# A change to a kernel

A Trainium2 kernel in raw Bass. Each change is traced through the code before it is run; then its result is given, and at the end why.

## The inputs

From the reference program:

~~~python
D_MODEL = 1024
BATCH = 1
SEQ = 512
DEPTH = 2
N_MIXERS = 3
N_HEADS = 8
HEAD_DIM = 128
WIDTH = N_HEADS * HEAD_DIM
ROPE_THETA = 10000.0
NORM_EPS = 1e-6
Q_BLOCK = 128
MOBA_BLOCK = 256
MOBA_TOPK = 3
MOBA_Q_CHUNK = 8
DIFF_SUB_DIM = HEAD_DIM // 2
DIFF_LAMBDA_STD = 0.1
kernel_name = "hybrid_moba_fox_diffattn_gated"
_drawn_inputs = setup_inputs
def setup_inputs(seed: int = 0) -> dict:
    key = jax.random.key(seed)
    ks = jax.random.split(key, 20)
    na, nbl, nc = _layers_of(0), _layers_of(1), _layers_of(2)
    f32 = jnp.float32
    w_in_scale = D_MODEL ** -0.5
    w_out_scale = WIDTH ** -0.5
    def gain(k, shape):
        return 1.0 + 0.02 * jax.random.normal(k, shape, f32)
    return {
        "x": jax.random.normal(ks[0], (BATCH, SEQ, D_MODEL), f32),
        "norm_g": gain(ks[1], (DEPTH, D_MODEL)),
        "w_out": jax.random.normal(ks[2], (DEPTH, WIDTH, D_MODEL), f32) * w_out_scale,
        "a_w_in": jax.random.normal(ks[3], (na, D_MODEL, 4 * WIDTH), f32) * w_in_scale,
        "a_q_norm": gain(ks[4], (na, HEAD_DIM)),
        "a_k_norm": gain(ks[5], (na, HEAD_DIM)),
        "b_w_in": jax.random.normal(ks[6], (nbl, D_MODEL, 4 * WIDTH + N_HEADS), f32) * w_in_scale,
        "b_f_bias": jax.random.uniform(ks[7], (nbl, N_HEADS), f32, minval=1.0, maxval=4.0),
        "b_q_norm": gain(ks[8], (nbl, HEAD_DIM)),
        "b_k_norm": gain(ks[9], (nbl, HEAD_DIM)),
        "c_w_in": jax.random.normal(ks[10], (nc, D_MODEL, 4 * WIDTH), f32) * w_in_scale,
        "c_q_norm": gain(ks[11], (nc, DIFF_SUB_DIM)),
        "c_k_norm": gain(ks[12], (nc, DIFF_SUB_DIM)),
        "c_lambda_q1": DIFF_LAMBDA_STD * jax.random.normal(ks[13], (nc, DIFF_SUB_DIM), f32),
        "c_lambda_k1": DIFF_LAMBDA_STD * jax.random.normal(ks[14], (nc, DIFF_SUB_DIM), f32),
        "c_lambda_q2": DIFF_LAMBDA_STD * jax.random.normal(ks[15], (nc, DIFF_SUB_DIM), f32),
        "c_lambda_k2": DIFF_LAMBDA_STD * jax.random.normal(ks[16], (nc, DIFF_SUB_DIM), f32),
        "c_subln": gain(ks[17], (nc, HEAD_DIM)),
    }
def setup_inputs(seed=0):
    import zlib
    import numpy as np
    out = dict(_drawn_inputs(seed))
    spreads = {}
    factors = {'norm_g': 5.593, 'a_q_norm': 8.0, 'a_k_norm': 8.0, 'b_q_norm': 8.0, 'b_k_norm': 8.0}
    for name, (base, spread) in spreads.items():
        noise = np.random.default_rng([zlib.crc32(name.encode()), seed]).standard_normal(out[name].shape)
        drawn = base * np.exp(spread * noise) if base else spread * noise
        out[name] = __import__('jax').numpy.asarray(drawn.astype(out[name].dtype))
    for name, factor in factors.items():
        out[name] = (out[name] * factor).astype(out[name].dtype)
    return out
~~~

## The kernel

This version passes the check below. Parts that the changes do not touch are left out, as marked.

~~~python
from contextlib import ExitStack
import concourse.bass as bass
import concourse.mybir as mybir
P = 128
SEQ = 512
DM = 1024
HEADS = 8
LAYERS = 2
TILES = SEQ // P
KC = DM // P
CH = 4 * P
OUT_CHUNKS = DM // CH
JOBS = HEADS + OUT_CHUNKS
WARM_UPS = 2
RAW = 4
EPS = 1e-6
SCALE = float(P) ** -0.5
MASKED = -3.0e38
NO_MIN = 3.0e38
LO_ROW = 32
TRI = sum(P * (t + 1) for t in range(TILES))
F32 = mybir.dt.float32
F32R = mybir.dt.float32r
BF16 = mybir.dt.bfloat16
ALU = mybir.AluOpType
ACT = mybir.ActivationFunctionType
AX = mybir.AxisListType
S_AT = {3: (3, 0), 2: (4, 0), 1: (5, 0), 0: (5, 256)}
T_ORDER = (3, 2, 1, 0)
PT_AT = {0: (3, 0), 1: (4, 0), 2: (5, 0), 3: (5, 256)}
P_COL = {t: sum(P * (u + 1) for u in range(t)) for t in range(TILES)}
PT_COL = {j: sum(SEQ - P * i for i in range(j)) for j in range(TILES)}
PT_GROUPS = ((0,), (1,), (2, 3))
POOL_FIRST = {0: 1, 1: 1, 2: 2, 4: 2, 6: 2}
DVE_FIRST = (3, 5, 7)
QUAD = 32
QUADS = P // QUAD
def build_trunk(nc, x, norm_g, w_out, a_w_in, a_q_norm, a_k_norm, b_w_in, b_f_bias, b_q_norm,
                b_k_norm, rope_cos, rope_sin, out):
    with ExitStack() as ctx:
        def sb(name, shape, dt=F32):
            return ctx.enter_context(nc.sbuf_tensor(name, shape, dt))
        def sem(name):
            return ctx.enter_context(nc.semaphore(name))
# ... lines 45 to 50 left out
        with nc.sbuf_tensor("first_raw", [P, KC, CH], F32) as first_raw, \
             nc.sbuf_tensor("wf_raw", [P, KC, HEADS], F32) as wf_raw, \
             nc.sbuf_tensor("gains", [P, 2, P], F32) as gains, \
             nc.sbuf_tensor("xn_2", [P, DM], F32) as xn_2:
# ... lines 55 to 67 left out
        cos_t = sb("cos_t", [P, TILES, 2, P])
        sin_t = sb("sin_t", [P, TILES, 2, P])
        ident = sb("ident", [P, P])
        one = sb("one", [1, P])
        strip = sb("strip", [P, SEQ])
        junk = sb("junk", [P, 2, P], BF16)
        wf = sb("wf", [P, KC, LO_ROW + HEADS], F32R)
        fbias = sb("fbias", [HEADS, 1])
        ssx = sb("ssx", [P, TILES, 2])
        msx = sb("msx", [P, TILES])
        ssq = sb("ssq", [P, 2, 2])
        msq = sb("msq", [P, 2, 2])
        rstd = sb("rstd", [P, 2, 2])
        power = sb("power", [P, 2])
        eps = sb("eps", [P, 2])
        negmax = sb("negmax", [P, TILES])
        rowsum = sb("rowsum", [P, TILES])
        rinv = sb("rinv", [P, TILES])
        gate = sb("gate", [1, TILES])
        banks = ctx.enter_context(nc.psum_tensor("banks", [P, 8, SEQ], F32))
        Z_BANK, Y_BANK, QT_BANK = 2, 3, 6
        GAIN_BANKS = (2, 5)
        FORGET_BANK = 4
        x_in = [sem(f"x_in{t}") for t in range(TILES)]
        small_in = sem("small_in")
        tables_in = sem("tables_in")
        x_half = [sem(f"x_half{n}") for n in range(2)]
        gain_spread = sem("gain_spread")
        ones_row = sem("ones_row")
        gain_in = [sem(f"gain_in{n}") for n in range(LAYERS)]
# ... lines 98 to 119 left out
        msq_set = sem("msq_set")
        rstd_set = sem("rstd_set")
        rot_set = sem("rot_set")
        qkn_set = sem("qkn_set")
# ... lines 124 to 132 left out
        pThi_set = sem("pThi_set")
        pTlo_set = sem("pTlo_set")
# ... lines 135 to 141 left out
        gate_set = sem("gate_set")
# ... lines 143 to 151 left out
        block = ctx.enter_context(nc.Block())
        def wait(eng, s, n):
            if not isinstance(n, int) or n > 0:
                eng.wait_ge(s, n)
        def f32(ap):
            return ap.bitcast(F32)
        def bcast(ap, n):
            return ap.unsqueeze(1).broadcast_to([ap.shape[0], n, ap.shape[1]])
        def qkv_bank(layer, h, t):
            return (0, 1, 3, 4)[t] if layer == 0 and isinstance(h, int) and h == 0 else t % 2
        def raw_chunk(j, k):
            if isinstance(j, int) and j < 2:
                return first_raw[:, k, :] if j == 0 else (w_raw[:, k, :] if k < RAW else first_raw[:, k - RAW, :])
            return w_raw[:, k % RAW, :]
        def turn_bank(layer, t):
            return 3 if layer == 0 and t == 1 else QT_BANK
        def unit_bank(c, t):
            return QT_BANK if c == 0 and t == 3 else t
        out_parts = [(unit_bank(c, t), t, slice(c * CH, (c + 1) * CH)) for c in range(OUT_CHUNKS) for t in range(TILES)]
        bank, t, cols = out_parts.pop()
        out_parts += [(bank, t, slice(cols.start, cols.start + CH // 2)),
                      (QT_BANK, t, slice(cols.start + CH // 2, cols.stop))]
        sin_flat = sin_t[:, :, :, :].rearrange("p a b n -> p (a b n)")
        cos_flat = cos_t[:, :, :, :].rearrange("p a b n -> p (a b n)")
        f_lo, f_exp, ones = sin_flat[0:HEADS, 0:SEQ], sin_flat[0:HEADS, SEQ:], cos_flat[0:HEADS, SEQ:]
        f_all = rot[:, :, :, :].rearrange("p a b n -> p (a b n)")[0:HEADS, :]
        bias_of = {3: sin_flat[:, 0:4 * P], 2: sin_flat[:, 4 * P:7 * P], 1: cos_flat[:, 2 * P:4 * P], 0: sin_flat[:, 7 * P:]}
        c_row = cos_flat[:, SEQ:]
        c_rows = nc.dram_tensor("c_rows", (HEADS, SEQ), F32, kind="Internal").ap()
        def normed(layer, t):
            if layer == 0 and t == 2:
                return xn_2[:, :]
            if t == 0 or (layer == 1 and t % 2 == 0):
                return qkn[:, :, :, :].rearrange("p a b n -> p (a b n)")
            return probs[:, 0:DM]
        def heads_loop(eng, layer, first, period, last):
            first(layer)
            period(layer, 0, 0)
            with eng.Fori(0, HEADS // 2 - 1) as i:
                for s in range(2):
                    period(layer, 2 * i + 1 + s, 1 - s)
            last(layer)
        @block.sync
        def _(sp):
            w_in = (a_w_in, b_w_in)
            def load_job(layer, h, src_of, bias=False):
                j = JOBS * layer + h
                for k in range(KC):
                    sp.wait_ge(wlo_set, KC * j + k - RAW + 1)
                    load_chunk(w_raw[:, k % RAW, :], src_of(k), raw_in[k % RAW])
                    if bias and k == RAW:
                        load_c(h - 1)
            def load_chunk(dst, src, loaded):
                if len(src.shape) == 3:
                    dst = dst.rearrange("p (g n) -> p g n", n=P)
                sp.dma_start(dst, src).then_inc(loaded, 16)
            def load_first(ks):
                for k in ks:
                    load_chunk(first_raw[:, k, :], head_src(0, 0)(k), first_in[k])
            def head_src(layer, h):
                def src(k):
                    rows = w_in[layer][0, k * P:(k + 1) * P, 0:4 * DM].rearrange("p (g n) -> p g n", g=4)
                    return rows[:, :, bass.ds(h * P, P)]
                return src
            def out_src(layer, c):
                return lambda k: w_out[layer, k * P:(k + 1) * P, c * CH:(c + 1) * CH]
            def load_x(t):
                sp.dma_start(xs[:, t, :], x[0, t * P:(t + 1) * P, :]).then_inc(x_in[t], 16)
            def load_second():
                for k in range(RAW):
                    load_chunk(w_raw[:, k, :], head_src(0, 1)(k), raw_in[k])
                sp.wait_ge(wlo_set, 4)
                sp.wait_ge(wlo_odd, 1)
                for k in range(RAW, KC):
                    load_chunk(first_raw[:, k - RAW, :], head_src(0, 1)(k), first_in[k - RAW])
            def load_tables():
                for m in range(2):
                    sp.dma_start(gains[:, m, :], (a_q_norm, a_k_norm)[m][0].partition_broadcast(P)).then_inc(tables_in, 16)
                sp.dma_start(cos_t[:, :, 1, :], rope_cos.rearrange("(t p) n -> p t n", p=P)).then_inc(tables_in, 16)
                sp.dma_start(sin_t[:, :, 1, :], rope_sin.rearrange("(t p) n -> p t n", p=P)).then_inc(tables_in, 16)
            def load_forget():
                sp.dma_start(wf_raw[:, :, :], b_w_in[0, :, 4 * DM:].rearrange("(k p) n -> p k n", p=P)).then_inc(small_in, 16)
                sp.dma_start(fbias[:, :], b_f_bias[0].rearrange("(h o) -> h o", o=1)).then_inc(small_in, 16)
# ... lines 235 to 245 left out
            def load_c(h):
                wait(sp, bias_set, h)
                sp.dma_start(c_row, c_rows[bass.ds(h, 1), :].rearrange("o n -> (o n)").partition_broadcast(P)).then_inc(c_in, 16)
            for layer in range(LAYERS):
# ... lines 250 to 260 left out
                if layer + 1 < LAYERS:
                    sp.wait_ge(ylo_set, HEADS * (layer + 1))
                    sp.dma_start(gz[:, :, :].rearrange("p a n -> p (a n)"),
                                 norm_g[layer + 1].partition_broadcast(P)).then_inc(gain_in[layer + 1], 16)
                    sp.dma_start(cos_t[:, 0, 0, :], b_q_norm[0].partition_broadcast(P)).then_inc(qk_gain_in, 16)
                    sp.dma_start(cos_t[:, 0, 1, :], b_k_norm[0].partition_broadcast(P)).then_inc(qk_gain_in, 16)
            for n, (_, t, cols) in enumerate(out_parts):
                sp.wait_ge(x_added, TILES * OUT_CHUNKS * (LAYERS - 1) + n + 1)
                sp.dma_start(out[0, t * P:(t + 1) * P, cols], xs[:, t, cols]).then_inc(out_saved, 16)
            sp.wait_ge(out_saved, 16 * len(out_parts))
        @block.tensor
        def _(pe):
            def three(dst, pairs, first, last):
                n = len(pairs)
                for m, ((ah, al), (bh, bl)) in enumerate(pairs):
                    pe.matmul(dst, ah, bh, start=first and m == 0, stop=False)
                    pe.matmul(dst, ah, bl, start=False, stop=False)
                    mm = pe.matmul(dst, al, bh, start=False, stop=last and m == n - 1)
                return mm
            def warm_up():
                for _ in range(WARM_UPS):
                    pe.transpose(banks[:, Y_BANK, 0:P], ident[:, :], ident[:, :])
            def spread_gain():
                pe.wait_ge(ones_row, 1)
                pe.wait_ge(gain_in[0], 16)
                for half in range(2):
                    pe.matmul(banks[:, GAIN_BANKS[half], :], one[:, :], gz[0:1, half, :],
                              start=True, stop=True).then_inc(gain_spread, 1)
            def turn_hidden(layer, t):
                for half in range(2):
                    turn_half(layer, t, half)
            def turn_half(layer, t, half):
                n = TILES * layer + t
                buf = normed(layer, t)
                pe.wait_ge(xn_set, 2 * n + half + 1)
                wait(pe, hTlo_set, 2 * (n - 1 - (layer == 0 and t < 3)) + half + 1)
                for k in range(4):
                    c = half * 4 + k
                    mm = pe.transpose(banks[:, turn_bank(layer, t) + half, k * P:(k + 1) * P],
                                      buf[:, c * P:(c + 1) * P], ident[:, :])
                mm.then_inc(hT_turned, 1)
            def qkv_part(layer, h, slot, t, ks):
                for k in ks:
                    if isinstance(h, int) and h == 0 and k % 4 == 0:
                        pe.wait_ge(hTlo_set, 2 * (TILES * layer + t) + k // 4 + 1)
                    mm = three(banks[:, qkv_bank(layer, h, t), 0:3 * P],
                               [((hT_hi[:, k, t * P:(t + 1) * P], hT_lo[:, k, t * P:(t + 1) * P]),
                                 (w_hi[:, slot, k, 0:3 * P], w_lo[:, slot, k, 0:3 * P]))], k == 0, k == KC - 1)
                if k == KC - 1:
                    mm.then_inc(a_done, 1)
            def qkv(layer, h, slot, t):
                a = TILES * (HEADS * layer + h) + t
                wait(pe, qkn_set, a - 1)
                if isinstance(a, int) and a == TILES:
                    for k in range(KC):
                        first_w(1, k)
                        qkv_part(layer, h, slot, t, (k,))
                    return
                if t == 0:
                    pe.wait_ge(wlo_set, KC * (JOBS * layer + h + 1))
                qkv_part(layer, h, slot, t, range(KC))
            def first_w(j, k):
                if k in DVE_FIRST:
                    pe.wait_ge(wlo_odd, len(DVE_FIRST) * j + DVE_FIRST.index(k) + 1)
                else:
                    pe.wait_ge(wlo_set, KC * j + sum(by for n, by in POOL_FIRST.items() if n <= k))
            def zproj(layer, h, slot):
                g = HEADS * layer + h
                wait(pe, gate_set, g)
                mm = three(banks[:, Z_BANK, :],
                           [((w_hi[:, slot, k, 3 * P:], w_lo[:, slot, k, 3 * P:]),
                             (hT_hi[:, k, :], hT_lo[:, k, :])) for k in range(KC)], True, True)
                mm.then_inc(z_done, 1)
            def scores(layer, h, s):
                g = HEADS * layer + h
                pe.wait_ge(qkTlo_set, 2 * (g + 1))
                wait(pe, pTlo_set, 3 * g)
                wait(pe, y_gated, g)
                for t in T_ORDER:
                    bank, col = S_AT[t]
                    w = P * (t + 1)
                    dst = banks[:, bank, col:col + w]
                    rows = slice(t * P, (t + 1) * P)
                    qh, ql = qkT_hi[:, 0, rows], qkT_lo[:, 0, rows]
                    kh, kl = qkT_hi[:, 1, 0:w], qkT_lo[:, 1, 0:w]
                    pe.matmul(dst, qh, kh, start=True, stop=False)
                    pe.matmul(dst, qh, kl, start=False, stop=False)
                    mm = pe.matmul(dst, ql, kh, start=False, stop=True)
                    if t != 1:
                        mm.then_inc(s_done, 1)
            def turn_probs(layer, h):
                g = HEADS * layer + h
                pe.wait_ge(probs_set, TILES * (g + 1))
                for js in PT_GROUPS:
                    for j in js:
                        bank, col = PT_AT[j]
                        for t in range(j, TILES):
                            mm = pe.transpose(banks[:, bank, col + (t - j) * P:col + (t - j + 1) * P],
                                              probs[:, P_COL[t] + j * P:P_COL[t] + (j + 1) * P], ident[:, :])
                    mm.then_inc(p_turned, 1)
            def values(layer, h, s):
                g = HEADS * layer + h
                pe.wait_ge(pTlo_set, 3 * (g + 1))
                pe.wait_ge(vlo_set, TILES * (g + 1))
                parts = ((v_hi, pT_hi), (v_hi, pT_lo), (v_lo, pT_hi))
                work = [(0, *parts[0]), *((j, *ab) for j in range(1, TILES) for ab in parts),
                        (0, *parts[1]), (0, *parts[2])]
                for n, (j, a, b) in enumerate(work):
                    w = SEQ - j * P
                    mm = pe.matmul(banks[:, Y_BANK, j * P:SEQ], a[:, s, j, :], b[:, PT_COL[j]:PT_COL[j] + w],
                                   start=n == 0, stop=n == len(work) - 1)
                mm.then_inc(y_done, 1)
            def project(layer, c, t, ks, first, last):
                mm = three(banks[:, unit_bank(c, t), :],
                           [((yT_hi[:, k, t * P:(t + 1) * P], yT_lo[:, k, t * P:(t + 1) * P]),
                             (w_hi[:, c, k, :], w_lo[:, c, k, :])) for k in ks], first, last)
                if last:
                    mm.then_inc(o_done, 1)
            def project_part(bank, t, cols):
                w = slice(cols.start - CH, cols.stop - CH)
                mm = three(banks[:, bank, 0:w.stop - w.start],
                           [((yT_hi[:, k, t * P:(t + 1) * P], yT_lo[:, k, t * P:(t + 1) * P]),
                             (w_hi[:, 1, k, w], w_lo[:, 1, k, w])) for k in range(HEADS)], True, True)
                mm.then_inc(o_done, 1)
            def forget():
                pe.wait_ge(wf_split, 2)
                pe.wait_ge(hTlo_set, 2 * TILES * LAYERS)
                pe.wait_ge(pTlo_set, 3 * HEADS)
                for k in range(KC):
                    pe.matmul(banks[0:LO_ROW + HEADS, FORGET_BANK, :], wf[:, k, :], hT_hi[:, k, :], start=k == 0, stop=False)
                    mm = pe.matmul(banks[0:LO_ROW + HEADS, FORGET_BANK, :], wf[:, k, :], hT_lo[:, k, :],
                                   start=False, stop=k == KC - 1)
                mm.then_inc(f_done, 1)
# ... lines 394 to 425 left out
            def period(layer, h, s):
                qkv(layer, h + 1, 1 - s, 0)
                qkv(layer, h + 1, 1 - s, 1)
                scores(layer, h, s)
                qkv(layer, h + 1, 1 - s, 2)
                qkv(layer, h + 1, 1 - s, 3)
                turn_probs(layer, h)
                zproj(layer, h + 1, 1 - s)
                values(layer, h, s)
            def last(layer):
                g = HEADS * (layer + 1)
                u = TILES * OUT_CHUNKS * layer
                h = HEADS - 1
                pe.wait_ge(wlo_set, KC * (JOBS * layer + HEADS + 1))
                pe.wait_ge(ylo_set, g - 2)
                pe.wait_ge(qkn_set, TILES * g)
                project(layer, 0, 0, range(6), True, False)
                project(layer, 0, 1, range(2), True, False)
                scores(layer, h, 1)
                project(layer, 0, 1, range(2, 6), False, False)
                pe.wait_ge(ylo_set, g - 1)
                project(layer, 0, 0, [6], False, False)
                project(layer, 0, 1, [6], False, False)
                project(layer, 0, 3, range(5), True, False)
                turn_probs(layer, h)
                project(layer, 0, 3, range(5, 7), False, False)
                pe.wait_ge(gate_set, g)
                project(layer, 0, 2, range(3), True, False)
                values(layer, h, 1)
                project(layer, 0, 2, range(3, 7), False, False)
                pe.wait_ge(ylo_set, g)
                for t in range(TILES):
                    project(layer, 0, t, [h], False, True)
                pe.wait_ge(wlo_set, KC * (JOBS * layer + HEADS + 2))
                for t in range(TILES):
                    pe.wait_ge(x_added, u + 1 + t)
                    if layer + 1 == LAYERS and t == TILES - 1:
                        for part in out_parts[-2:]:
                            project_part(*part)
                    else:
                        project(layer, 1, t, range(HEADS), True, True)
                    if layer + 1 < LAYERS and t >= 1:
                        turn_hidden(layer + 1, t - 1)
# ... lines 469 to 471 left out
        def _(act):
            def split_w(layer, h, slot, ks):
                j = JOBS * layer + h
                for k in ks:
                    if k == 0:
                        if isinstance(h, int) and h < 2:
                            wait(act, o_done, TILES * (OUT_CHUNKS * (layer - 1) + h + 1))
                        else:
                            wait(act, z_done, HEADS * layer + h - 1)
                    raw = raw_chunk(j, k)
                    if isinstance(j, int) and j == 0:
                        act.wait_ge(first_in[k], 16)
                    elif isinstance(j, int) and j == 1:
                        act.wait_ge(first_in[k - RAW] if k >= RAW else raw_in[k], 32 if k >= RAW else 16)
                    else:
                        act.wait_ge(raw_in[k % RAW], 16 * (2 * (j - 1) + k // RAW))
                    act.activation(w_hi[:, slot, k, :], raw, ACT.Copy).then_inc(whi_set, 1)
            def square_x(layer, t):
                n = TILES * layer + t
                if layer == 0:
                    act.wait_ge(x_in[t], 16)
                else:
                    act.wait_ge(x_added, TILES * OUT_CHUNKS * layer - TILES + t + 1)
                act.activation(hT_hi[:, :, t * P:(t + 1) * P], xs[:, t, :].rearrange("p (k n) -> p k n", k=KC),
                               ACT.Square, scale=DM ** -0.5, accum_out=ssx[:, t, 0:1]).then_inc(xsq_set, 1)
            def square_half(half):
                act.wait_ge(x_half[half], 16)
                sq = act.activation(hT_hi[:, 4 * half:4 * half + 4, 0:P],
                                    xs[:, 0, half * DM // 2:(half + 1) * DM // 2].rearrange("p (k n) -> p k n", k=4),
                                    ACT.Square, scale=DM ** -0.5, accum_out=ssx[:, 0, half:half + 1])
                if half:
                    sq.then_inc(xsq_set, 1)
            def split_hidden(layer, t):
                n = TILES * layer + t
                for half in range(2):
                    act.wait_ge(hT_turned, 2 * n + half + 1)
                    act.activation(hT_hi[:, 4 * half:4 * half + 4, t * P:(t + 1) * P],
                                   banks[:, turn_bank(layer, t) + half, :].rearrange("p (k n) -> p k n", k=4),
                                   ACT.Copy).then_inc(hThi_set, 1)
            def read_qkv(layer, h, s, t):
                a = TILES * (HEADS * layer + h) + t
                act.wait_ge(a_done, a + 1)
                wait(act, rstd_set, a - 1)
                wait(act, ssq_set, a)
                for m in range(2):
                    sq = act.activation(junk[:, m, :], banks[:, qkv_bank(layer, h, t), m * P:(m + 1) * P],
                                        ACT.Square, scale=SCALE, accum_out=ssq[:, t % 2, m:m + 1])
                sq.then_inc(ssq_set, 1)
                act.activation(v_hi[:, s, t, :], banks[:, qkv_bank(layer, h, t), 2 * P:3 * P], ACT.Copy).then_inc(vhi_set, 1)
            def split_qk(layer, h):
                g = HEADS * layer + h
                for m in range(2):
                    act.wait_ge(qk_turned, g + 1)
                    act.activation(qkT_hi[:, m, :], banks[:, QT_BANK + m, :], ACT.Copy).then_inc(qkThi_set, 1)
            def exps(layer, h):
                g = HEADS * layer + h
                for n, t in enumerate(T_ORDER):
                    part = probs[:, P_COL[t]:P_COL[t] + P * (t + 1)]
                    act.wait_ge(max_set, TILES * g + n + 1)
                    act.activation(part, part, ACT.Exp, bias=negmax[:, t:t + 1], scale=-1.0,
                                   accum_out=rowsum[:, t:t + 1]).then_inc(exp_set, 1)
            def split_probs(layer, h):
                g = HEADS * layer + h
                for n, js in enumerate(PT_GROUPS):
                    w = sum(SEQ - j * P for j in js)
                    c = PT_COL[js[0]]
                    act.wait_ge(p_turned, 3 * g + n + 1)
                    act.activation(pT_hi[:, c:c + w], banks[:, PT_AT[js[0]][0], 0:w], ACT.Copy).then_inc(pThi_set, 1)
            def normalise(layer, h):
                g = HEADS * layer + h
                for n, t in enumerate(T_ORDER):
                    p = probs[:, P_COL[t]:P_COL[t] + P * (t + 1)]
                    act.wait_ge(rinv_set, TILES * g + n + 1)
                    act.activation(p, p, ACT.Copy, scale=rinv[:, t:t + 1]).then_inc(probs_set, 1)
            def split_y(layer, h):
                g = HEADS * layer + h
                act.wait_ge(y_gated, g + 1)
                act.activation(yT_hi[:, bass.ds(h, 1), :].rearrange("p a n -> p (a n)"), gz[:, 1, :],
                               ACT.Copy).then_inc(yhi_set, 1)
            def exp_z(layer, h):
                g = HEADS * layer + h
                act.wait_ge(z_done, g + 1)
                wait(act, gate_set, g)
                act.activation(gz[:, 0, :], banks[:, Z_BANK, :], ACT.Exp, scale=-1.0).then_inc(ez_set, 1)
                act.wait_ge(ez_set, g + 1)
                act.activation(gz[:, 0, :], gz[:, 0, :], ACT.Copy, bias=1.0).then_inc(ez1_set, 1)
# ... lines 558 to 600 left out
            def begin(layer, h):
                split_qk(layer, h)
                if not isinstance(h, int) or h > 0:
                    split_y(layer, h - 1)
# ... lines 605 to 619 left out
            def last(layer):
                h = HEADS - 1
                begin(layer, h)
                exps(layer, h)
                normalise(layer, h)
                split_w(layer, h + 2, 1, (0, 1, 2, 3, 4))
                split_probs(layer, h)
                split_w(layer, h + 2, 1, (5, 6, 7))
                split_y(layer, h)
                if layer + 1 < LAYERS:
                    for t in range(TILES):
                        split_w(layer + 1, 0, 0, (2 * t, 2 * t + 1))
                        square_x(layer + 1, t)
                        if t >= 1:
                            split_hidden(layer + 1, t - 1)
# ... lines 635 to 637 left out
        def _(dve):
            def sum_halves():
                dve.wait_ge(xsq_set, 1)
                dve.tensor_scalar(msx[:, 0:1], ssx[:, 0, 0:1], EPS, ssx[:, 0, 1:2], ALU.add, ALU.add).then_inc(xms_set, 1)
            def norm_x(layer, t):
                for half in range(2):
                    norm_half(layer, t, half)
            def norm_half(layer, t, half):
# ... lines 646 to 653 left out
                dve.wait_ge(xrs_set, n + 1)
                wait(dve, hT_turned, 2 * (n - 1) if layer or t == 3 else 0)
                cols = slice(half * DM // 2, (half + 1) * DM // 2)
                dve.scalar_tensor_tensor(out=buf[:, cols], in0=xs[:, t, cols], scalar=ssx[:, t, 1:2],
                                         in1=gain, op0=ALU.mult, op1=ALU.mult).then_inc(xn_set, 1)
            def split_hidden(layer, t):
                for half in range(2):
                    split_half(layer, t, half)
            def split_half(layer, t, half):
                n = TILES * layer + t
                dve.wait_ge(hThi_set, 2 * n + half + 1)
                dst = slice(4 * half, 4 * half + 4), slice(t * P, (t + 1) * P)
                dve.tensor_tensor(hT_lo[:, dst[0], dst[1]],
                                  banks[:, turn_bank(layer, t) + half, :].rearrange("p (k n) -> p k n", k=4),
                                  f32(hT_hi[:, dst[0], dst[1]]), ALU.subtract).then_inc(hTlo_set, 1)
            def split_first_w(j, ks):
                for k in ks:
                    dve.wait_ge(whi_set, KC * j + k + 1)
                    dve.tensor_tensor(w_lo[:, j, k, :], raw_chunk(j, k), f32(w_hi[:, j, k, :]),
                                      ALU.subtract).then_inc(wlo_odd, 1)
            def scale_gain():
                dve.wait_ge(tables_in, 64)
                dve.tensor_scalar(gains[:, 0, :], gains[:, 0, :], SCALE, None, ALU.mult).then_inc(tables_set, 1)
            def split_v(layer, h, s, t):
                a = TILES * (HEADS * layer + h) + t
                dve.wait_ge(vhi_set, a + 1)
                dve.tensor_tensor(v_lo[:, s, t, :], banks[:, qkv_bank(layer, h, t), 2 * P:3 * P], f32(v_hi[:, s, t, :]),
                                  ALU.subtract).then_inc(vlo_set, 1)
            def norm_qk(layer, h, t):
                a = TILES * (HEADS * layer + h) + t
                dve.wait_ge(rstd_set, a + 1)
                wait(dve, qkn_set, a - 1)
                if layer == 1:
                    for m in range(2):
                        last = dve.scalar_tensor_tensor(out=qkn[:, t, m, :], in0=banks[:, qkv_bank(layer, h, t), m * P:(m + 1) * P],
                                                        scalar=rstd[:, t % 2, m:m + 1], in1=cos_t[:, 0, m, :],
                                                        op0=ALU.mult, op1=ALU.mult)
                    last.then_inc(qkn_set, 1)
                    return
                for m in range(2):
                    swapped = banks[:, qkv_bank(layer, h, t), m * P:(m + 1) * P].rearrange("p (a n) -> p a n", a=2)[:, ::-1, :]
                    dve.scalar_tensor_tensor(out=rot[:, t % 2, m].rearrange("p (a n) -> p a n", a=2), in0=swapped,
                                             scalar=rstd[:, t % 2, m:m + 1],
                                             in1=sin_t[:, t, m].rearrange("p (a n) -> p a n", a=2),
                                             op0=ALU.mult, op1=ALU.mult).then_inc(rot_set, 1)
                dve.wait_ge(rot_set, 4 * a + 2)
                for m in range(2):
                    part = banks[:, qkv_bank(layer, h, t), m * P:(m + 1) * P]
                    dve.scalar_tensor_tensor(out=part, in0=part, scalar=rstd[:, t % 2, m:m + 1], in1=cos_t[:, t, m],
                                             op0=ALU.mult, op1=ALU.mult).then_inc(rot_set, 1)
                dve.wait_ge(rot_set, 4 * a + 4)
                dve.tensor_tensor(qkn[:, t, :, :], banks[:, qkv_bank(layer, h, t), 0:2 * P].rearrange("p (m n) -> p m n", m=2),
                                  rot[:, t % 2, :, :], ALU.add).then_inc(qkn_set, 1)
            def turn_qk(layer, h):
                g = HEADS * layer + h
                dve.wait_ge(qkn_set, TILES * (g + 1))
                for a in range(QUADS):
                    tokens = qkn[a * QUAD:(a + 1) * QUAD, :, :, :].rearrange("p t m c -> p m t c")
                    for b in range(QUADS):
                        turned = banks[b * QUAD:(b + 1) * QUAD, QT_BANK:QT_BANK + 2, :].rearrange("p m (t c) -> p m t c", t=TILES)
                        at = dve.transpose(turned[:, :, :, a * QUAD:(a + 1) * QUAD], tokens[:, :, :, b * QUAD:(b + 1) * QUAD])
                at.then_inc(qk_turned, 1)
            def split_qk(layer, h):
                g = HEADS * layer + h
                for m in range(2):
                    dve.wait_ge(qkThi_set, 2 * g + m + 1)
                    dve.tensor_tensor(qkT_lo[:, m, :], banks[:, QT_BANK + m, :], f32(qkT_hi[:, m, :]),
                                      ALU.subtract).then_inc(qkTlo_set, 1)
            def maxima(layer, h):
                g = HEADS * layer + h
                if isinstance(g, int) and g == 0:
                    dve.wait_ge(consts_set, 1)
                wait(dve, exp_set, TILES * g)
                wait(dve, p_turned, 3 * g)
                if layer == 1:
                    dve.wait_ge(bias_set, h + 1)
                for n, t in enumerate(T_ORDER):
                    bank, col = S_AT[t]
                    w = P * (t + 1)
                    if n < 3:
                        dve.wait_ge(s_done, 3 * g + n + 1)
                        dve.memset(gate[0:1, n:n + 1], 0.0)
                    dve.tensor_tensor_reduce(out=probs[:, P_COL[t]:P_COL[t] + w], in0=banks[:, bank, col:col + w],
                                             in1=bias_of[t] if layer else strip[:, SEQ - w:], scale=-1.0,
                                             scalar=NO_MIN, op0=ALU.add, op1=ALU.min,
                                             accum_out=negmax[:, t:t + 1]).then_inc(max_set, 1)
            def invert_sums(layer, h):
                g = HEADS * layer + h
                for n, t in enumerate(T_ORDER):
                    dve.wait_ge(exp_set, TILES * g + n + 1)
                    dve.reciprocal(rinv[:, t:t + 1], rowsum[:, t:t + 1]).then_inc(rinv_set, 1)
            def split_probs(layer, h):
                g = HEADS * layer + h
                for n, js in enumerate(PT_GROUPS):
                    w = sum(SEQ - j * P for j in js)
                    c = PT_COL[js[0]]
                    dve.wait_ge(pThi_set, 3 * g + n + 1)
                    dve.tensor_tensor(pT_lo[:, c:c + w], banks[:, PT_AT[js[0]][0], 0:w], f32(pT_hi[:, c:c + w]),
                                      ALU.subtract).then_inc(pTlo_set, 1)
            def gate_y(layer, h):
                g = HEADS * layer + h
                dve.wait_ge(y_done, g + 1)
                dve.wait_ge(gate_set, g + 1)
                dve.tensor_tensor(gz[:, 1, :], banks[:, Y_BANK, :], gz[:, 1, :], ALU.mult).then_inc(y_gated, 1)
            def low_y(layer, h):
                g = HEADS * layer + h
                dve.wait_ge(yhi_set, g + 1)
                row = bass.ds(h, 1)
                dve.tensor_tensor(yT_lo[:, row, :].rearrange("p a n -> p (a n)"), gz[:, 1, :],
                                  f32(yT_hi[:, row, :].rearrange("p a n -> p (a n)")),
                                  ALU.subtract).then_inc(ylo_set, 1)
            def silu_part(layer, h, n):
                g = HEADS * layer + h
                part = gz[:, 0, n * P:(n + 1) * P]
                if n == 0:
                    dve.wait_ge(ez1_set, 5 * g + 1)
                dve.reciprocal(part, part).then_inc(ez1_set, 1)
                if n == 3:
                    dve.wait_ge(ez1_set, 5 * g + 5)
                    wait(dve, ylo_set, g)
                    dve.tensor_tensor(gz[:, 1, :], banks[:, Z_BANK, :], gz[:, 0, :], ALU.mult).then_inc(gate_set, 1)
            def add_unit(layer, u):
                c, t = divmod(u, TILES)
                n = TILES * OUT_CHUNKS * layer + u
                dve.wait_ge(o_done, n + 1)
                part = xs[:, t, c * CH:(c + 1) * CH]
                dve.tensor_tensor(part, banks[:, unit_bank(c, t), :], part, ALU.add).then_inc(x_added, 1)
            def add_part(n, bank, t, cols):
                dve.wait_ge(o_done, TILES * OUT_CHUNKS * (LAYERS - 1) + n + 1)
                dve.tensor_tensor(xs[:, t, cols], banks[:, bank, 0:cols.stop - cols.start], xs[:, t, cols],
                                  ALU.add).then_inc(x_added, 1)
            def forget_logits():
                dve.wait_ge(f_act, 1)
                dve.scalar_tensor_tensor(out=f_all, in0=banks[0:HEADS, FORGET_BANK, :], scalar=fbias[:, 0:1], in1=f_lo,
                                         op0=ALU.add, op1=ALU.add).then_inc(f_step, 1)
                dve.wait_ge(f_step, 1)
                dve.scalar_tensor_tensor(out=f_exp, in0=f_all, scalar=-1.0, in1=f_all, op0=ALU.mult,
                                         op1=ALU.max).then_inc(f_step, 1)
            def cumulate():
                dve.wait_ge(f_act, 3)
                dve.scalar_tensor_tensor(out=f_lo, in0=f_all, scalar=0.0, in1=f_exp, op0=ALU.min,
                                         op1=ALU.subtract).then_inc(f_step, 1)
                dve.wait_ge(f_step, 3)
                dve.wait_ge(ones_set, 1)
                dve.tensor_tensor_scan(f_all, ones, f_lo, 0.0, ALU.mult, ALU.subtract).then_inc(f_step, 1)
            def first(layer):
# ... lines 800 to 828 left out
                else:
                    dve.wait_ge(qk_gain_in, 32)
                    dve.tensor_scalar(cos_t[:, 0, 0, :], cos_t[:, 0, 0, :], SCALE, None, ALU.mult).then_inc(tables_set, 1)
                    dve.wait_ge(tables_set, 3)
                    split_v(layer, 0, 0, 0)
# ... lines 834 to 844 left out
            def begin(layer, h):
                late = not isinstance(h, int) or h > 0
                if late:
                    gate_y(layer, h - 1)
                split_qk(layer, h)
                if late:
                    low_y(layer, h - 1)
# ... lines 852 to 863 left out
                split_v(layer, h + 1, 1 - s, 2)
                norm_qk(layer, h + 1, 2)
                split_v(layer, h + 1, 1 - s, 3)
                norm_qk(layer, h + 1, 3)
                split_probs(layer, h)
                turn_qk(layer, h + 1)
            def last(layer):
                h = HEADS - 1
                begin(layer, h)
                silu_part(layer, h, 0)
                maxima(layer, h)
                silu_part(layer, h, 1)
                invert_sums(layer, h)
                for n in range(2, 4):
                    silu_part(layer, h, n)
                split_probs(layer, h)
                gate_y(layer, h)
                low_y(layer, h)
                if layer + 1 == LAYERS:
                    for n, part in enumerate(out_parts):
                        add_part(n, *part)
                    return
                for u in range(TILES * OUT_CHUNKS):
                    add_unit(layer, u)
                    t = u - TILES
                    if t >= 0:
                        norm_x(layer + 1, t)
                        if t >= 1:
                            split_hidden(layer + 1, t - 1)
# ... lines 893 to 895 left out
        def _(pool):
            def split_w(layer, h, slot, ks, by=1):
                j = JOBS * layer + h
                for k in ks:
                    wait(pool, whi_set, KC * j + k + 1)
                    raw = raw_chunk(j, k)
                    pool.tensor_tensor(w_lo[:, slot, k, :], raw, f32(w_hi[:, slot, k, :]),
                                       ALU.subtract).then_inc(wlo_set, by)
            def rstd_x(layer, t):
                n = TILES * layer + t
                if n > 0:
                    pool.wait_ge(xsq_set, n + 1)
                    pool.tensor_tensor(msx[:, t:t + 1], ssx[:, t, 0:1], eps[:, 0:1], ALU.add).then_inc(xms_set, 1)
                pool.wait_ge(xms_set, n + 1)
                pool.tensor_tensor(ssx[:, t, 1:2], msx[:, t:t + 1], power[:, 0:1],
                                   ALU.pow).then_inc(xrs_set, 1)
            def rstd_qk(layer, h, t):
                a = TILES * (HEADS * layer + h) + t
                pool.wait_ge(ssq_set, a + 1)
                wait(pool, qkn_set, a - 1)
                pool.tensor_tensor(msq[:, t % 2, :], ssq[:, t % 2, :], eps[:, :], ALU.add).then_inc(msq_set, 1)
                pool.wait_ge(msq_set, a + 1)
                pool.tensor_tensor(rstd[:, t % 2, :], msq[:, t % 2, :], power[:, :], ALU.pow).then_inc(rstd_set, 1)
            pool.memset(one[:, :], 1.0).then_inc(ones_row, 1)
            pool.memset(ident[:, :], 0.0)
            pool.memset(strip[:, :], 0.0)
            pool.memset(f32(wf[:, :, :]), 0.0)
            pool.memset(eps[:, :], EPS)
            pool.memset(power[:, :], -0.5).then_inc(const_steps, 1)
            pool.wait_ge(const_steps, 1)
            pool.affine_select(out=ident[:, :], in_=ident[:, :], compare_op=ALU.not_equal, fill=1.0, base=0,
                               pattern=[[-1, P]], channel_multiplier=1)
# ... lines 928 to 930 left out
            def first(layer):
                if layer == 0:
# ... lines 933 to 957 left out
                    return
                pool.wait_ge(qkn_set, TILES * HEADS)
                pool.memset(ones, 1.0).then_inc(ones_set, 1)
                rstd_qk(layer, 0, 0)
# ... lines 962 to 965 left out
            def mask_bias(h):
                pool.wait_ge(max_set, TILES * (HEADS + h))
                pool.wait_ge(c_in, 16 * (h + 1))
                for t in T_ORDER:
                    w = P * (t + 1)
                    added = pool.tensor_tensor(bias_of[t], c_row[:, 0:w], strip[:, SEQ - w:], ALU.add)
                added.then_inc(bias_set, 1)
# ... lines 973 to 985 left out
            def last(layer):
                if layer == 1:
                    mask_bias(HEADS - 1)
                split_w(layer, HEADS + 1, 1, range(KC))
                if layer + 1 < LAYERS:
                    for t in range(TILES):
                        split_w(layer + 1, 0, 0, (2 * t, 2 * t + 1))
                        rstd_x(layer + 1, t)
            for layer in range(LAYERS):
                heads_loop(pool, layer, first, period, last)
_INS = ["x", "norm_g", "w_out", "a_w_in", "a_q_norm", "a_k_norm", "b_w_in", "b_f_bias", "b_q_norm", "b_k_norm"]
_OUT = ((1, SEQ, DM), "float32")
def rope_constants():
    import numpy as np
    half = P // 2
    inv = 1.0 / np.float32(10000.0) ** (np.arange(0, P, 2, dtype=np.float32) / np.float32(P))
    ang = np.arange(SEQ, dtype=np.float32)[:, None] * inv.astype(np.float32)[None, :]
    cos, sin = np.cos(ang).astype(np.float32), np.sin(ang).astype(np.float32)
    assert cos.shape == (SEQ, half)
    return np.concatenate([cos, cos], 1), np.concatenate([-sin, sin], 1)
def kernel(**inputs):
# ... lines 1007 to 1013 left out
    for name, a in given.items():
        arrays[f"in_{name}_dram"] = a
        args.append(nc.dram_tensor(f"in_{name}_dram", a.shape, mybir.dt.from_np(a.dtype), kind="ExternalInput").ap())
    shape, dtype = _OUT
    args.append(nc.dram_tensor("out_0_dram", shape, mybir.dt.from_np(np.dtype(dtype)), kind="ExternalOutput").ap())
# ... lines 1019 to 1022 left out
~~~

## The check

Each version is built for the chip and then run in the instruction-level simulator with its race detector on. The run must end, and the outputs must be finite and agree with the reference within bounds. A version can fail by a data race, a semaphore race, a deadlock, NaN or inf, wrong values, a read of memory that it has not written, or a refusal by the build. The simulator fills memory that was never written with NaN and refuses most reads of bytes that still belong to an earlier tile.

## Change 1, to the kernel above

~~~diff
--- before.py
+++ after.py
@@ -75,9 +75,9 @@
         fbias = sb("fbias", [HEADS, 1])
         ssx = sb("ssx", [P, TILES, 2])
         msx = sb("msx", [P, TILES])
-        ssq = sb("ssq", [P, 2, 2])
+        ssq = sb("ssq", [P, TILES, 2])
         msq = sb("msq", [P, 2, 2])
-        rstd = sb("rstd", [P, 2, 2])
+        rstd = sb("rstd", [P, TILES, 2])
         power = sb("power", [P, 2])
         eps = sb("eps", [P, 2])
         negmax = sb("negmax", [P, TILES])
@@ -85,7 +85,7 @@
         rinv = sb("rinv", [P, TILES])
         gate = sb("gate", [1, TILES])
         banks = ctx.enter_context(nc.psum_tensor("banks", [P, 8, SEQ], F32))
-        Z_BANK, Y_BANK, QT_BANK = 2, 3, 6
+        Z_BANK, Y_BANK, QT_BANK, SPARE_BANK = 2, 3, 4, 6
         GAIN_BANKS = (2, 5)
         FORGET_BANK = 4
         x_in = [sem(f"x_in{t}") for t in range(TILES)]
@@ -158,19 +158,21 @@
         def bcast(ap, n):
             return ap.unsqueeze(1).broadcast_to([ap.shape[0], n, ap.shape[1]])
         def qkv_bank(layer, h, t):
-            return (0, 1, 3, 4)[t] if layer == 0 and isinstance(h, int) and h == 0 else t % 2
+            return (0, 1, 3, 4)[t] if layer == 0 and isinstance(h, int) and h == 0 else (0, 1, 6, 7)[t]
         def raw_chunk(j, k):
             if isinstance(j, int) and j < 2:
                 return first_raw[:, k, :] if j == 0 else (w_raw[:, k, :] if k < RAW else first_raw[:, k - RAW, :])
             return w_raw[:, k % RAW, :]
         def turn_bank(layer, t):
-            return 3 if layer == 0 and t == 1 else QT_BANK
+            if layer == 1:
+                return QT_BANK
+            return 3 if t == 1 else SPARE_BANK
         def unit_bank(c, t):
-            return QT_BANK if c == 0 and t == 3 else t
+            return SPARE_BANK if c == 0 and t == 3 else t
         out_parts = [(unit_bank(c, t), t, slice(c * CH, (c + 1) * CH)) for c in range(OUT_CHUNKS) for t in range(TILES)]
         bank, t, cols = out_parts.pop()
         out_parts += [(bank, t, slice(cols.start, cols.start + CH // 2)),
-                      (QT_BANK, t, slice(cols.start + CH // 2, cols.stop))]
+                      (SPARE_BANK, t, slice(cols.start + CH // 2, cols.stop))]
         sin_flat = sin_t[:, :, :, :].rearrange("p a b n -> p (a b n)")
         cos_flat = cos_t[:, :, :, :].rearrange("p a b n -> p (a b n)")
         f_lo, f_exp, ones = sin_flat[0:HEADS, 0:SEQ], sin_flat[0:HEADS, SEQ:], cos_flat[0:HEADS, SEQ:]
@@ -310,7 +312,7 @@
                     mm.then_inc(a_done, 1)
             def qkv(layer, h, slot, t):
                 a = TILES * (HEADS * layer + h) + t
-                wait(pe, qkn_set, a - 1)
+                wait(pe, qkn_set, a - TILES + 1)
                 if isinstance(a, int) and a == TILES:
                     for k in range(KC):
                         first_w(1, k)
@@ -440,19 +442,17 @@
                 pe.wait_ge(ylo_set, g - 2)
                 pe.wait_ge(qkn_set, TILES * g)
                 project(layer, 0, 0, range(6), True, False)
-                project(layer, 0, 1, range(2), True, False)
+                project(layer, 0, 1, range(6), True, False)
                 scores(layer, h, 1)
-                project(layer, 0, 1, range(2, 6), False, False)
                 pe.wait_ge(ylo_set, g - 1)
-                project(layer, 0, 0, [6], False, False)
-                project(layer, 0, 1, [6], False, False)
-                project(layer, 0, 3, range(5), True, False)
+                for t in range(2):
+                    project(layer, 0, t, [6], False, False)
+                project(layer, 0, 3, range(7), True, False)
+                pe.wait_ge(gate_set, g)
+                project(layer, 0, 2, range(2), True, False)
                 turn_probs(layer, h)
-                project(layer, 0, 3, range(5, 7), False, False)
-                pe.wait_ge(gate_set, g)
-                project(layer, 0, 2, range(3), True, False)
+                project(layer, 0, 2, range(2, 7), False, False)
                 values(layer, h, 1)
-                project(layer, 0, 2, range(3, 7), False, False)
                 pe.wait_ge(ylo_set, g)
                 for t in range(TILES):
                     project(layer, 0, t, [h], False, True)
@@ -511,11 +511,11 @@
             def read_qkv(layer, h, s, t):
                 a = TILES * (HEADS * layer + h) + t
                 act.wait_ge(a_done, a + 1)
-                wait(act, rstd_set, a - 1)
+                wait(act, rstd_set, a - TILES + 1)
                 wait(act, ssq_set, a)
                 for m in range(2):
                     sq = act.activation(junk[:, m, :], banks[:, qkv_bank(layer, h, t), m * P:(m + 1) * P],
-                                        ACT.Square, scale=SCALE, accum_out=ssq[:, t % 2, m:m + 1])
+                                        ACT.Square, scale=SCALE, accum_out=ssq[:, t, m:m + 1])
                 sq.then_inc(ssq_set, 1)
                 act.activation(v_hi[:, s, t, :], banks[:, qkv_bank(layer, h, t), 2 * P:3 * P], ACT.Copy).then_inc(vhi_set, 1)
             def split_qk(layer, h):
@@ -686,20 +686,20 @@
                 if layer == 1:
                     for m in range(2):
                         last = dve.scalar_tensor_tensor(out=qkn[:, t, m, :], in0=banks[:, qkv_bank(layer, h, t), m * P:(m + 1) * P],
-                                                        scalar=rstd[:, t % 2, m:m + 1], in1=cos_t[:, 0, m, :],
+                                                        scalar=rstd[:, t, m:m + 1], in1=cos_t[:, 0, m, :],
                                                         op0=ALU.mult, op1=ALU.mult)
                     last.then_inc(qkn_set, 1)
                     return
                 for m in range(2):
                     swapped = banks[:, qkv_bank(layer, h, t), m * P:(m + 1) * P].rearrange("p (a n) -> p a n", a=2)[:, ::-1, :]
                     dve.scalar_tensor_tensor(out=rot[:, t % 2, m].rearrange("p (a n) -> p a n", a=2), in0=swapped,
-                                             scalar=rstd[:, t % 2, m:m + 1],
+                                             scalar=rstd[:, t, m:m + 1],
                                              in1=sin_t[:, t, m].rearrange("p (a n) -> p a n", a=2),
                                              op0=ALU.mult, op1=ALU.mult).then_inc(rot_set, 1)
                 dve.wait_ge(rot_set, 4 * a + 2)
                 for m in range(2):
                     part = banks[:, qkv_bank(layer, h, t), m * P:(m + 1) * P]
-                    dve.scalar_tensor_tensor(out=part, in0=part, scalar=rstd[:, t % 2, m:m + 1], in1=cos_t[:, t, m],
+                    dve.scalar_tensor_tensor(out=part, in0=part, scalar=rstd[:, t, m:m + 1], in1=cos_t[:, t, m],
                                              op0=ALU.mult, op1=ALU.mult).then_inc(rot_set, 1)
                 dve.wait_ge(rot_set, 4 * a + 4)
                 dve.tensor_tensor(qkn[:, t, :, :], banks[:, qkv_bank(layer, h, t), 0:2 * P].rearrange("p (m n) -> p m n", m=2),
@@ -707,6 +707,7 @@
             def turn_qk(layer, h):
                 g = HEADS * layer + h
                 dve.wait_ge(qkn_set, TILES * (g + 1))
+                wait(dve, pTlo_set, 3 * g)
                 for a in range(QUADS):
                     tokens = qkn[a * QUAD:(a + 1) * QUAD, :, :, :].rearrange("p t m c -> p m t c")
                     for b in range(QUADS):
@@ -870,12 +871,10 @@
             def last(layer):
                 h = HEADS - 1
                 begin(layer, h)
-                silu_part(layer, h, 0)
+                for n in range(4):
+                    silu_part(layer, h, n)
                 maxima(layer, h)
-                silu_part(layer, h, 1)
                 invert_sums(layer, h)
-                for n in range(2, 4):
-                    silu_part(layer, h, n)
                 split_probs(layer, h)
                 gate_y(layer, h)
                 low_y(layer, h)
@@ -912,10 +911,10 @@
             def rstd_qk(layer, h, t):
                 a = TILES * (HEADS * layer + h) + t
                 pool.wait_ge(ssq_set, a + 1)
-                wait(pool, qkn_set, a - 1)
-                pool.tensor_tensor(msq[:, t % 2, :], ssq[:, t % 2, :], eps[:, :], ALU.add).then_inc(msq_set, 1)
+                wait(pool, qkn_set, a - TILES + 1)
+                pool.tensor_tensor(msq[:, t % 2, :], ssq[:, t, :], eps[:, :], ALU.add).then_inc(msq_set, 1)
                 pool.wait_ge(msq_set, a + 1)
-                pool.tensor_tensor(rstd[:, t % 2, :], msq[:, t % 2, :], power[:, :], ALU.pow).then_inc(rstd_set, 1)
+                pool.tensor_tensor(rstd[:, t, :], msq[:, t % 2, :], power[:, :], ALU.pow).then_inc(rstd_set, 1)
             pool.memset(one[:, :], 1.0).then_inc(ones_row, 1)
             pool.memset(ident[:, :], 0.0)
             pool.memset(strip[:, :], 0.0)
~~~

### Trace

1. The diff, in order.
- `ssq`, `rstd`: shape `[P, 2, 2]` becomes `[P, TILES, 2]`; `msq` keeps two slots.
- `QT_BANK` 6 becomes 4, `SPARE_BANK` = 6.
- `qkv_bank`: steady banks `t % 2` become (0, 1, 6, 7).
- `turn_bank`: layer 1 takes 4 and 5, layer 0 keeps 6/7 and 3/4. `unit_bank` and the last output part keep 6.
- PE `qkv`: `qkn_set` wait goes from a-1 to a-3.
- PE `last`: `project` pieces reordered, `gate_set` wait moved before `turn_probs`.
- ACT `read_qkv`: `rstd_set` wait a-3, `ssq[:, t]`.
- DVE `norm_qk`: `rstd[:, t]`. `turn_qk`: added `pTlo_set` wait of 3g.
- DVE `last`: all four `silu_part` calls before `maxima`.
- Pool `rstd_qk`: `qkn_set` wait a-3, new indices.

2. Size and operands. Each enlarged buffer goes from 16 to 32 bytes per partition, 32 bytes more in total. All remain fp32. `ssq[:, t, m:m + 1]` and `rstd[:, t, m:m + 1]` are [P, 1] as before. The Pool operands stay in SBUF.

3. Does the weaker PE wait let a bank be overwritten? For h=1, t=0, a=4: bank 0, wait `qkn_set` 1, so tile 0 is normed. For t=1, a=5: bank 1, wait 2. For t=2, a=6, bank 6 was last a layer 0 hidden-turn bank; PE already passed `hTlo_set` 2*3+1+1=8 in `qkv(0,0,3)`, so both its readers finished. Bank 7 likewise. At h=2, t=2, a=10: wait 7, covering tile 6, which held bank 6. At a=63 the wait is 60, covering tile 59, the previous bank 7 tile. ACT's `v_hi` read is behind `vhi_set`, awaited by `split_v`; the printed period calls put `split_v` ahead of `norm_qk`, and the Vector queue is strict FIFO. The reuse distance is four and the wait matches it.

4. ssq and rstd slots. ACT at tile a rewrites `ssq[:, t]`, last used by tile a-4. `rstd_set` >= a-3 means Pool completed the power for tile a-4, which follows its add that read `ssq`. Pool rewrites `rstd[:, t]` after `qkn_set` >= a-3, so the DVE multiplications for tile a-4 are done. ACT's `ssq_set` wait of a still orders successive uses of `junk`.

5. `msq[:, t % 2, :]` keeps distance two, while its wait now covers only a-4. Can add(a) overwrite what pow(a-2) still reads? Take a=10: pow(8) reads slot 0, then add(9) writes slot 1, then pow(9) first passes `msq_set` >= 10, then add(10) writes slot 0. `msq_set` reaches 10 on completion of add(9), which comes after pow(8) on the same queue. The Trainium skill's GPSIMD reference says a core finishes its share of one instruction before starting the next, and that completion means all eight cores have finished and their writes landed. Thus completion of add(9) on all cores puts pow(8) behind it, and each core touches only its own partitions. RAW from add to pow keeps its own `msq_set` wait. The narrow slot survives the weaker wait.

6. Banks 4 and 5 are now shared by transposed q/k, scores and transposed probabilities. `scores(h)` waits `qkTlo_set` 2(g+1), so DVE has read both halves; each read waited `qkThi_set`, so ACT has too. `turn_probs(h)` follows `probs_set`, hence all maxima. `turn_qk(h+1)` uses g+1 in its wait: for h=0 it needs 3, for h=3 it needs 12, for h=6 it needs 21. These are exactly the splits of head h, and each implies the ACT read through `pThi_set`. DVE's own `split_probs(h)` comes before it, so this self-wait can be met. For the first head the count is 0. Then bank 4 held qkv tile 3, consumed by `qkn_set` 4, and bank 5 held the spread gain; the rows feeding that head were normalised before its projections. Bank order closes for the steady loop.

7. Within q/k splitting, ACT may read bank 5 while DVE reads bank 4. The PSUM page calls even two reads of one bank and quadrant a collision; these are different banks, and DVE reads each bank after ACT's increment for it. PE fills 6 and 7 and DVE writes 4 and 5; those are disjoint too.

8. PE `last`, layer 0, g=8. `qkn_set` 32 frees banks 0, 1 and 6. `project(0,0)` and `project(0,1)` take k=0..5 after `ylo_set` 6; k=6 follows `ylo_set` 7. Tile 3 takes 0..6 in bank 6. Tile 2 takes 0..1, then 2..6 in bank 2 after `gate_set` 8. Every tile takes k=7 after `ylo_set` 8. Each k occurs once, and start is true only on the first piece of each bank's group.

9. Can the earlier `gate_set` wait form a cycle? PE issued `zproj(7)` in the preceding period and `scores(7)` before the wait. DVE's gate needs `ez1_set`, then `ylo_set` 7 (layer 0), which `begin` supplies through `low_y(6)`. The old DVE order already needed `ez1_set` 5g+1 before `maxima`, so `exp_z` must precede `exps` on ACT, although its call is in omitted lines. Nothing here requires PE's `turn_probs(7)`. DVE then runs maxima, ACT runs exps and normalise, and PE proceeds. No cycle is present.

10. Layer 1 hidden turns use 4 and 5. `values(0,7)` has passed `pTlo_set` 24, so the probability readers finished. Successive turns wait for `hTlo_set`: for n=5, half=0, the count is 9, meaning the previous occupant of bank 4 has been split. Projections of chunk 1 use 0..3. `qkv(1,0)` uses 0, 1, 6, 7; banks 0 and 1 follow units 4 and 5 through norm and hidden splits, and bank 6 follows unit 3 in DVE order.

11. Does `FORGET_BANK = 4` meet the new `turn_qk(1,0)`? PE writes it after `hTlo_set` 16 and `pTlo_set` 24, after the hidden readers. `forget_logits` reads it on DVE. The old `scores(1,0)` wrote bank 4 on `qkTlo_set` 18, which points to this read already lying before `split_qk(1,0)`. Whether it also lies before `turn_qk(1,0)` is in omitted lines of `first` (partly left out). The printed lines do not show the opposite order, so this stays a residual risk.

12. Final output: the split parts use banks 3 and 6 after `x_added` u+4. Unit 3, the previous bank 6 group, is therefore added; bank 3 was released by head 7's gating and by unit 3's order before the new start. Separate banks keep the two start flags from clearing each other's bits.

13. Forecast: the version should pass. The riskiest new access is `turn_qk(h+1)` writing banks 4 and 5, closed by `wait(dve, pTlo_set, 3 * g)` together with the q/k split wait in `scores`. The omitted forget order is the main remaining doubt, and would point to a race or wrong values if unfavourable.

Verdict before the run: it passes the check (chance of passing: 82 in 100).

### Result

The version passed the check. It also gave the right result on a Trainium2 chip.

## Why change 1 passed

A near version failed with a data race:

~~~text
RaceCondition: Single-core race (core 0)
WRITE(banks) without proper synchronization with prior op READ(banks) which is DVE instruction #113, but this WRITE is only synchronized with DVE instructions through #111.
Prior Instruction I-3478 : DVE TensorTensor wait:S[pThi_set]>=2 out=[dt.float32r@pT_lo_set+512:[[1280, 128], [1, 384]]] in=[dt.float32@banks_set+2048:[[4096, 128], [1, 384]], dt.float32@pT_hi_set+512:[[1280, 128], [1, 384]]] op=AluOpType.subtract  update:S[pTlo_set]++1
Current Instruction I-3482 : DVE StreamTranspose wait:S[qkn_set]>=8 out=[dt.float32@banks_set+2048:[[4096, 32], [128, 8], [1, 32]]] in=[dt.float32@qkn_set:[[1024, 32], [128, 2], [256, 4], [1, 32]]] 
~~~

From that version to this one:

~~~diff
--- before.py
+++ after.py
@@ -708,4 +708,5 @@
                 g = HEADS * layer + h
                 dve.wait_ge(qkn_set, TILES * (g + 1))
+                wait(dve, pTlo_set, 3 * g)
                 for a in range(QUADS):
                     tokens = qkn[a * QUAD:(a + 1) * QUAD, :, :, :].rearrange("p t m c -> p m t c")
~~~

The riskiest place is `turn_qk`. With `QT_BANK` at 4 it writes banks 4 and 5, which `split_probs` of the previous head reads through `PT_AT`. Both are DVE instructions. In the kernel before the change the transpose wrote banks 6 and 7, so the two did not share a bank.

The line that holds is `wait(dve, pTlo_set, 3 * g)`. For the second head g is 1, so it waits for 3, all three splits of head 0. `split_probs(layer, h)` stands before `turn_qk(layer, h + 1)`, so the wait can be met.

The near version lacks only that line. Its message names I-3478, a subtract that waits `pThi_set` >= 2 and reads `banks` from element 2048. At 512 elements per bank that is bank 4, the second group of head 0. I-3482, a transpose waiting `qkn_set` >= 8, writes the same start. It is ordered with DVE only through #111, while the read is #113.

The message points to the rule: the checker wants a completed semaphore wait or an explicit drain between a DVE read and a later DVE write of the same bytes. The Trainium skill's VectorE page measures stale data for same-engine read-after-write. It measures no case of this write-after-read, so harm on a chip from the near version is not run.

PE's later reuse is ordered by `qkTlo_set` and `pTlo_set`.

The trace in hindsight. The forecast was right. Step 6 decided it. It found the new sharing of banks 4 and 5 and closed it with the added wait, whose counts recompute as 3, 12 and 21 for h = 0, 3 and 6.

Step 5 also holds on recount: add(9) raises `msq_set` to 10, and pow(9) waits for that before add(10).

Step 11 rested on left-out lines of `first` for the order of the forget read before `turn_qk(1,0)`. Step 9 inferred the place of `exp_z` from the old DVE order, since its call is not printed. The pass settles both for the simulator, and the chip run gave the right result. The trace named no fault, only the doubt of step 11.

To carry over. When a change moves an engine's output onto bytes of PSUM banks that the same engine reads earlier in its queue, check for a semaphore wait that counts those reads as complete, or an explicit drain, since the checker does not accept queue order for it.
